# A change to a kernel

A Trainium2 kernel in raw Bass. Each change is traced through the code before it is run; then its result is given, and at the end why.

## The inputs

From the reference program:

~~~python
D_MODEL = 2048
BATCH = 1
SEQ = 512
DEPTH = 2
DEC_BATCH = 8
DEC_SEQ = 1
PAST_LEN = 512
PAGE_SIZE = 128
N_A = DEPTH // 2
N_B = DEPTH - N_A
D_POOL = D_MODEL
POOL_WINDOWS = (2, 4, 8, 16)
N_POOL_GROUPS = len(POOL_WINDOWS)
POOL_GROUP = D_POOL // N_POOL_GROUPS
POOL_BUF = max(POOL_WINDOWS) - 1
HEAD_DIM = 128
N_HEADS = D_MODEL // HEAD_DIM
N_KV = 4
GROUP_REP = N_HEADS // N_KV
D_ATT = N_HEADS * HEAD_DIM
D_KV = N_KV * HEAD_DIM
N_BRANCH = 3
CMP_LEN = 32
CMP_STRIDE = 16
SLC_BLOCK = 64
N_SEL = 8
WINDOW = 512
N_BUCKETS = 32
MAX_DISTANCE = 128
Q_BLOCK = 32
RMS_EPS = 1e-6
SCALE = HEAD_DIM ** -0.5
NEG_INF = -1e30
FORCE_SCORE = 1e9
kernel_name = 'yoco_pool_nsa_decode_step'
~~~

The reference program's inputs, by name, type and shape:

~~~text
x_prompt: float32 [1, 512, 2048]
x_sample: float32 [8, 1, 2048]
state_pool: float32 [1, 8, 15, 2048]
cache_k_cmp: float32 [40, 128, 4, 128]
cache_v_cmp: float32 [40, 128, 4, 128]
cache_k_slc: float32 [40, 128, 4, 128]
cache_v_slc: float32 [40, 128, 4, 128]
state_k_win: float32 [8, 512, 4, 128]
state_v_win: float32 [8, 512, 4, 128]
page_table: int32 [8, 4]
c_prompt: float32 [1, 2048]
c_sample: float32 [8, 2048]
g_norm: float32 [2, 2048]
w_ada: float32 [2, 2048, 6144]
b_ada: float32 [2, 6144]
w_in_a: float32 [1, 2048, 4096]
w_grp: float32 [1, 4, 512, 512]
pool_scale: float32 [1, 2048]
w_out_a: float32 [1, 2048, 2048]
g_kv: float32 [2048]
w_kv: float32 [2048, 3072]
pe_k: float32 [32, 128]
w_ck1: float32 [4096, 128]
w_ck2: float32 [128, 128]
pe_v: float32 [32, 128]
w_cv1: float32 [4096, 128]
w_cv2: float32 [128, 128]
rel_bias: float32 [32, 16]
w_in_b: float32 [1, 2048, 8240]
w_out_b: float32 [1, 2048, 2048]
g_final: float32 [2048]
~~~

## The kernel

This version passes the check below. Parts that the changes do not touch are left out, as marked.

~~~python
from contextlib import ExitStack
import numpy as np
import concourse.bass as bass
from concourse import mybir
F32 = mybir.dt.float32
F32R = mybir.dt.float32r
I32 = mybir.dt.int32
ALU = mybir.AluOpType
ACT = mybir.ActivationFunctionType
AX = mybir.AxisListType
P = 128
DM = 2048
KT = DM // P
TP, TS = 512, 8
T = TP + TS
HT = T // 2
NT = TP // P
ML = 48
NC = 9
NH, NKV, REP, HD = 16, 4, 4, 128
NBR = 3
PB = 15
WINDOWS = (2, 4, 8, 16)
NCMP = 31
CL, CS_ = 32, 16
NPG = 4
GLEN = 1025
# ... lines 28 to 30 left out
C_ID, C_ONE, C_RSUM, C_CNT, C_SELP, C_SEL19, C_OVL, C_IOTA, C_VIS, C_EPS, C_MSK, C_ROW, C_PER = 0, 128, 256, 384, 448, 480, 489, 498, 505, 506, 507, 571, 579
# ... lines 32 to 68 left out
def wait(eng, sem, value):
    if not (isinstance(value, int) and value <= 0):
        eng.wait_ge(sem, value)
class Own:
    def __init__(self, eng, sem):
        self.eng, self.sem, self.base, self.n = eng, sem, 0, 0
# ... lines 75 to 91 left out
def looped(eng, own, turns, body, head=1, tail=0):
    for i in range(head):
        own.turn(i, body)
    if turns > head + tail:
        with eng.Fori(head, turns - tail) as i:
            own.turn(i, body)
# ... lines 98 to 106 stand in the diff
    A = ins
    (y_prompt, y_sample, pool_p, k_cmp_p, v_cmp_p, k_slc_p, v_slc_p, k_win_p, v_win_p,
     pool_s, k_cmp_s, v_cmp_s, k_slc_s, v_slc_s, k_win_s, v_win_s) = outs
    with ExitStack() as ctx:
        def sem(name):
            return ctx.enter_context(nc.semaphore(name))
# ... lines 113 to 115 left out
        cursor = [BASE]
        def place(name, shape, dt=F32):
            n = int(np.prod(shape[1:])) * 4
            t = nc.alloc_sbuf_tensor_at(name, list(shape), dt, offset=cursor[0])
            cursor[0] += (n + 31) // 32 * 32
            return t
        RAW = [place(f"raw{i}", [P, 4, 256]) for i in range(4)]
        HI = [place(f"w_hi{i}", [P, 4, 256], F32R) for i in range(2)]
        LO = [place(f"w_lo{i}", [P, 4, 256], F32R) for i in range(2)]
# ... lines 125 to 131 stand in the diff
        HL = place("h_lo", [P, KT, T], F32R)
        h_end = y_at = cursor[0]
        Y = place("y", [P, KT, T])
        x_at = cursor[0]
        X = place("x", [P, KT, T])
        c_at = cursor[0]
        END = 229368
        cursor[0] = h_at
        CROW = place("c_rows", [NC, DM])
# ... lines 141 to 160 stand in the diff
        HF = [place(f"h_full{i}", [P, T]) for i in range(3)]
        RMS = nc.alloc_sbuf_tensor_at("rms", [P, T], F32, offset=cursor[0] - T * 4)
        c_norm_end = cursor[0]
# ... lines 164 to 180 stand in the diff
        RT = [place(f"resid_tmp{i}", [P, TS]) for i in range(2)]
        ZS = nc.alloc_sbuf_tensor_at("z_pool", [P, KT, T], F32, offset=x_at)
        cursor[0] = c_norm_end
        KS = place("k_slc_T", [P, NKV, T])
# ... lines 185 to 190 left out
        cursor[0] = y_at
# ... lines 192 to 196 left out
        cursor[0] = h_at
# ... lines 198 to 203 left out
        cursor[0] = c_at + TS * P * 4
# ... lines 205 to 210 left out
        cursor[0] = x_at
# ... lines 212 to 218 left out
        cursor[0] = c_at + TS * P * 4
# ... lines 220 to 224 left out
        cursor[0] = keep_end
        SZD = place("z_silu_sample", [P, NBR, NH, TS])
        QD = place("q_sample", [P, NH, TS])
        STAT = place("row_stats", [P, 16])
        GF = nc.alloc_sbuf_tensor_at("gates_T", [48, T], F32, offset=y_at)
        assert cursor[0] <= END, cursor[0]
        cursor[0] = h_at
        cursor[0] = h_at
# ... lines 233 to 240 left out
        SD = [place(f"scores_sample{i}", [P, 513]) for i in range(2)]
        SC = place("scores_cmp", [P, NCMP])
# ... lines 243 to 253 left out
        cursor[0] = x_at
# ... lines 255 to 259 left out
        cursor[0] = y_at
        cursor[0] = h_at
        YN = [place(f"y_rows{i}", [P, DM]) for i in range(5)]
        assert cursor[0] <= h_end
        def bank(name):
            return ctx.enter_context(nc.psum_tensor(name, [P, 512], F32))
        D = [bank(f"acc{i}") for i in range(4)]
        S = [bank(f"work{i}") for i in range(3)]
        O = bank("out_acc")
# ... lines 269 to 272 left out
        vc_scr = dram("vc_scr", (NCMP, NKV * P))
        gd_scr = dram("gd_scr", (NBR, P))
        bd_scr = dram("bd_scr", (P, 513))
# ... lines 276 to 282 stand in the diff
        first_done = sem("first_tile_done")
        acc_free = sem("acc_free")
        own = {e: sem(f"own_{e}") for e in ("act", "dve", "pool", "pe")}
        s_con = sem("consts_in")
        s_rows = sem("setup_rows_in")
        s_x = [sem(f"x_rows_in{i}") for i in range(2)]
        s_rel = sem("rel_in")
        s_negrow = sem("neg_row")
# ... lines 291 to 302 stand in the diff
        sq_ready = sem("square_ready")
        sq_used = sem("square_used")
        rms_ready = sem("rms_ready")
# ... lines 306 to 310 left out
        h_ready = sem("h_ready")
        s_sp = sem("state_rows_in")
        s_ut = sem("u_turned")
        s_ute = sem("u_rows_ready")
# ... lines 315 to 318 left out
        s_x0 = sem("x_first_out")
# ... lines 320 to 382 left out
        def dyn(t, i, n=1):
            return t[:, bass.ds(i, n)] if not isinstance(i, int) else t[:, i:i + n]
        def flat(ap):
            return ap.rearrange("p a n -> p (a n)")
        def cols(w, j, at, n=256):
            w = w.rearrange("(k p) n -> p k n", p=P)[:, 4 * j:4 * j + 4]
            return w[:, :, bass.ds(at, n)] if not isinstance(at, int) else w[:, :, at:at + n]
        w_a, w_oa, w_kv, w_b, w_ob = A["w_in_a"][0], A["w_out_a"][0], A["w_kv"], A["w_in_b"][0], A["w_out_b"][0]
# ... lines 391 to 394 left out
        def _(sp):
            o = Own(sp, own["pe"])
            def load(q, j, src, n=256):
                wait(sp, lo_ready, 4 * q + j - 3)
                sp.dma_start(RAW[j][:, :, 0:n], src).then_inc(raw_full[j], 16)
            def quads(q0, w, n, at=lambda i: i * 256, first=0):
                def body(i):
                    if not (isinstance(i, int) and i < first):
# ... lines 403 to 417 stand in the diff
            quads(Q_OA, w_oa, 8)
            quads(Q_KV, w_kv, 12)
            for j in range(4):
                load(Q_G, j, cols(w_b, j, 4 * DM, 48), 48)
            sp.wait_ge(w_used, 4 * Q_G)
            sp.wait_ge(s_pt, 16)
            def page_loads(i, b, free, value, cache):
                page = [sp.value_load(PTAB[0:1, bass.ds(b * NPG + t, 1)], min_val=0, max_val=cache.shape[0] - 1) for t in range(NPG)]
                wait(sp, free, value)
# ... lines 427 to 444 left out
            def state_load(i, b, state):
                src = state.rearrange("b (t p) g d -> b p t (g d)", p=P)
                src = src[bass.ds(b, 1)] if not isinstance(b, int) else src[b:b + 1]
# ... lines 448 to 473 left out
            for t in range(5):
# ... lines 475 to 478 left out
                sp.dma_start(dst, YN[t][0:rows, :]).then_inc(yn_out, 16)
            sp.wait_ge(yn_out, 80)
        @block.gpsimd
        def _(pool):
            o = Own(pool, own["pool"])
            pool.dma_start(CON[:, :], A["consts"]).then_inc(s_con, 16)
            pool.dma_start(CROW[0:1, :], A["c_prompt"]).then_inc(s_rows, 16)
            pool.dma_start(CROW[1:NC, :], A["c_sample"]).then_inc(s_rows, 16)
# ... lines 487 to 517 stand in the diff
                    pool.wait_ge(tn_ready, KT * a + k + 1)
                    wait(pool, h_ready, KT * a + k - 2)
                    tn, hf = TN[k % 2][:, TP:T], HF[k % 3][:, TP:T]
                    o(nc.gpsimd.tensor_tensor(hf, tn, AMOD[:, l, k, 1:NC], ALU.mult))
                    nc.gpsimd.tensor_tensor(hf, hf, MODT[:, ML * l + k, 1:NC], ALU.add).then_inc(hfs_ready, 1)
            pool.wait_ge(amod, 1)
            apply(0)
# ... lines 525 to 530 stand in the diff
                    pool.dma_start(b_scr[4 * n:4 * n + 4], bass.AP(tensor=g_scr.tensor, offset=4 * n * 2 * GLEN + P,
                                                                   ap=[[2 * GLEN, 4], [-1, P], [1, 512]])).then_inc(s_bscr, 16)
                else:
                    c, b = divmod(n - NH // 4, TS)
                    pool.dma_start((k_win_s, v_win_s)[c][b, 0:TP - 1], A[("state_k_win", "state_v_win")[c]][b, 1:TP]).then_inc(s_copy, 16)
            pool.wait_ge(s_ute, 4)
            pool.dma_start(pool_p[0, 0], UT[0:PB, :]).then_inc(s_uo, 16)
            pool.dma_start(pool_s[0][:, PB - 1, :], UT[PB:PB + TS, :]).then_inc(s_uo, 16)
            for i in range(2):
                o(nc.gpsimd.memset(PAD[i][:, 0:16], 0.0))
            for g, w in enumerate(WINDOWS):
                for k in range(4 * g, 4 * g + 4):
# ... lines 543 to 545 left out
                    src, step = 0, 2
                    while step < w:
                        o(nc.gpsimd.tensor_tensor(PAD[1 - src][:, 16:16 + TP], PAD[src][:, 16:16 + TP], PAD[src][:, 16 - step:16 + TP - step], ALU.add))
                        src, step = 1 - src, 2 * step
# ... lines 550 to 573 left out
            pool.wait_ge(h_ready, 2 * KT)
            for i, n in enumerate("kv"):
                pool.dma_start(W2[i][:, :], A[f"w_c{n}2"]).then_inc(s_cw, 16)
                pool.dma_start(PE_[i][:, :], A[f"pe_{n}"]).then_inc(s_cw, 16)
            for i in range(6):
# ... lines 579 to 584 stand in the diff
            pool.wait_ge(acc_free, 2 * (D_G + 1))
            for br in range(NBR):
# ... lines 587 to 596 left out
            def head_loads(i):
# ... lines 598 to 600 left out
                for br, v in enumerate((kv_out_p[3], kv_out_p[5])):
                    src = gd(v)
                    src = src[bass.ds(g, 1)] if not isinstance(g, int) else src[g:g + 1]
# ... lines 604 to 610 left out
                for u in range(6):
# ... lines 612 to 617 left out
                    else:
                        at = 0
# ... lines 620 to 648 left out
            for br in range(2):
                def probs(i, br=br):
                    for s in range(4):
# ... lines 652 to 656 left out
                        nc.gpsimd.tensor_tensor(cut(PPAD[s % 2]), cut(PTD[br]), mk, ALU.mult).then_inc(pp_ready, 1)
                looped(pool, o, 2, probs)
            pool.wait_ge(ydec, 1)
            pool.dma_start(flat(X[:, :, :]), x_scr).then_inc(s_xb, 16)
            pool.wait_ge(s_copy, 16 * (1 + 2 * TS))
            pool.wait_ge(s_uo, 32)
        @block.scalar
# ... lines 664 to 681 stand in the diff
                wait(act, sq_used, KT * r + k - 1)
                nc.scalar.activation((SQ if r else SQ0)[slot][:, :], dyn(X, k).rearrange("p o t -> p (o t)"), ACT.Square).then_inc(sq_ready, 1)
            def squares(r, i):
                for mm in range(2):
# ... lines 686 to 716 stand in the diff
                for k in range(KT + 1):
                    if k < KT:
                        act.wait_ge(tn_ready, KT * a + k + 1)
                        if a == 3:
                            nc.scalar.activation(X[:, k, :], TN[k % 2][:, :], ACT.Copy, scale=vec(3, k)).then_inc(hf_ready, 1)
# ... lines 722 to 724 left out
                        wait(act, h_ready, KT * a + k - 2)
# ... lines 726 to 744 left out
            def dense_tile(q, d, mm):
                if mm == 0:
                    act.wait_ge(first_done, d + 1)
                else:
                    act.wait_ge(w_used, 4 * q + 4)
# ... lines 750 to 753 left out
            def u_pairs(i):
                for q, j in ahead(Q_U + i):
                    hi(q, j)
# ... lines 757 to 763 stand in the diff
                    hi(q, j)
                for mm in range(2):
                    dense_tile(Q_Z + i, D_Z + i, mm)
# ... lines 767 to 773 stand in the diff
            def y_hi(n, k):
                nc.scalar.activation(HH[:, k, :], Y[:, k, :], ACT.Copy).then_inc(ys_hi, 1)
# ... lines 776 to 791 left out
            def resid_pairs(r, q0, skip):
                def body(i):
                    for q, j in ahead(q0 + i):
                        if not (skip and isinstance(i, int) and i == 7 and j == 0):
                            hi(q, j)
                        if j == 1 and not (isinstance(i, int) and i == 0):
                            squares(r, i - 1)
# ... lines 799 to 804 left out
            for i, dst in enumerate((KCF, VCF, KS, VF, KW, VF)):
                if i == 5:
                    act.wait_ge(kv_tr, 20)
                def kv_pair(pp, i=i, dst=dst):
# ... lines 809 to 811 left out
                    for mm in range(2):
                        dense_tile(q, d, mm)
                        for half in range(2):
                            to = dyn(dst, 2 * pp + mm)[:, :, half * HT:(half + 1) * HT].rearrange("p o t -> p (o t)")
# ... lines 816 to 823 left out
            def pages_out(n, slot, used=None):
# ... lines 825 to 828 left out
                for g in (1, 3):
                    act.wait_ge(ctr, 4 * n + g + 1)
                    nc.scalar.activation(RT_T[slot][:, g, :], S[1][:, :], ACT.Copy).then_inc(ctre[1], 1)
            pages_out(0, 0)
            act.wait_ge(s_pee, 4)
            def hiddens(b):
                for kv in range(2):
                    if not (isinstance(b, int) and 2 * b + kv == 15):
                        pages_out(2 * b + kv + 1, 1 - kv)
                    hidden(2 * b + kv, kv, not (isinstance(b, int) and b == 0))
            looped(act, o, TS, hiddens, 1, 1)
# ... lines 840 to 845 stand in the diff
            act.wait_ge(w_used, 4 * (Q_G + 1))
            for half in range(2):
                last = nc.scalar.activation(GF[:, half * HT:(half + 1) * HT], D[half][0:48, 0:HT], ACT.Sigmoid)
            last.then_inc(acc_free, 2)
            def exps(n, u):
# ... lines 851 to 853 left out
                else:
                    at = 0
                    for t in range(NT):
                        w = P * (t + 1)
                        last = nc.scalar.activation(PR[:, at:at + w], PR[:, at:at + w], ACT.Exp,
                                                    bias=STAT[:, t:t + 1], accum_out=STAT[:, 4 + t:5 + t])
                        at += w
                    last.then_inc(e_done, 1)
            def turned(n, u):
# ... lines 863 to 869 left out
            def heads(i):
                for s in range(17):
                    if s < 16:
                        hi(Q_H + 4 * i + (s + 1) // 4, (s + 1) % 4)
                    if s >= 3 and s % 4 in (3, 0):
                        mm, blk = (0, s // 4) if s % 4 == 3 else (1, s // 4 - 1)
                        dense_tile(Q_H + 4 * i + blk, D_H + 4 * i + blk, mm)
                        if blk == 0:
# ... lines 878 to 880 left out
                            to = dyn(QD, 2 * i + mm).rearrange("p o b -> p (o b)")
                            nc.scalar.activation(to, D[2 * mm + 1][:, TP - HT:HT], ACT.Copy, scale=SCALE).then_inc(acc_free, 1)
                        else:
# ... lines 884 to 886 left out
                            to = dyn(SZD[:, blk - 1], 2 * i + mm).rearrange("p o b -> p (o b)")
# ... lines 888 to 909 left out
            for n in range(3):
                act.wait_ge(sd_step, n + 1)
                src = (SC[:, :], SD[0][:, :], SD[1][:, :])[n]
# ... lines 913 to 921 left out
        def _(dve):
            o = Own(dve, own["dve"])
            V = nc.vector
            def lo(q, j):
                dve.wait_ge(hi_ready, 4 * q + j + 1)
# ... lines 927 to 937 stand in the diff
                    dve.wait_ge(s_t, 2 + 4 * t + k4 + 1)
                    V.tensor_copy(X[:, 4 * k4:4 * k4 + 4, t * P:t * P + n],
                                  S[k4 % 2][:, :].rearrange("p (k t) -> p k t", k=4)[:, :, 0:n]).then_inc(s_te, 1)
            for n in range(6):
                dve.wait_ge(s_t, 22 + n + 1)
# ... lines 943 to 981 stand in the diff
                        t = n % 5
                        rows = P if t < NT else TS
                        dve.wait_ge(yn_tr, n + 1)
                        V.tensor_copy(YN[t][0:rows, 512 * k4:512 * k4 + 512], S[0][0:rows, :]).then_inc(yn_ready[0], 1)
            def apply(a):
                for k in range(KT + 2):
                    if k < KT:
                        if a or k >= 2:
                            dve.wait_ge(hf_ready, KT * a + k - 1)
                            if a in (0, 2):
                                wait(dve, hfs_ready, KT * (a // 2) + k - 1)
                        V.tensor_tensor(TN[k % 2][:, :], X[:, k, :], RSTD[:, :], ALU.mult).then_inc(tn_ready, 1)
                    if a == 3 and k in (7, 11, 15, 17):
                        y_rows({7: 0, 11: 1, 15: 2, 17: 3}[k])
                    if k >= 2 and a < 3:
                        dve.wait_ge(hhi_ready, KT * a + k - 1)
                        V.tensor_tensor(HL[:, k - 2, :], HF[(k - 2) % 3][:, :], HH[:, k - 2, :].bitcast(F32), ALU.subtract).then_inc(h_ready, 1)
            apply(0)
            def los(q0, n):
                def body(i):
# ... lines 1002 to 1008 stand in the diff
            dve.wait_ge(s_ps, 1)
            for g, w in enumerate(WINDOWS):
                us = Y[:, 4 * g:4 * g + 4, TP:T]
                ps = O[:, 32 * g:32 * g + 32].rearrange("p (k b) -> p k b", k=4)
                o(V.tensor_tensor(STMP[:, :, :], ps, us, ALU.add))
                last = V.scalar_tensor_tensor(out=us, in0=STMP[:, :, :], scalar=1.0 / w, in1=us, op0=ALU.mult, op1=ALU.subtract)
# ... lines 1015 to 1021 stand in the diff
            def y_lo(n, k):
                dve.wait_ge(ys_hi, KT * n + k + 1)
                V.tensor_tensor(HL[:, k, :], Y[:, k, :], HH[:, k, :].bitcast(F32), ALU.subtract).then_inc(ys, 1)
            pooled_lo(0)
            pooled_lo(1)
            for n in range(8):
# ... lines 1028 to 1033 stand in the diff
                    else:
                        dve.wait_ge(w_used, 4 * Q_MIX + n + 1)
                    m = 2 * n + mm
# ... lines 1037 to 1045 left out
            def resid(l, q0, d0):
                def body(i):
                    for q, j in ahead(q0 + i):
                        if not (l == 1 and isinstance(i, int) and i == 7 and j == 0):
                            lo(q, j)
                    for mm in range(2):
                        m = 2 * i + mm
                        if mm == 0:
                            dve.wait_ge(first_done, d0 + i + 1)
                        else:
                            dve.wait_ge(w_used, 4 * (q0 + i) + 4)
                        x = dyn(X, m).rearrange("p o t -> p (o t)")
                        gate = dyn(MODT, m + ML * l + 2 * KT).rearrange("p o n -> p (o n)")
                        a, b = D[2 * mm], D[2 * mm + 1]
                        V.scalar_tensor_tensor(out=x[:, 0:HT], in0=a[:, 0:HT], scalar=gate[:, 0:1], in1=x[:, 0:HT], op0=ALU.mult, op1=ALU.add)
                        V.scalar_tensor_tensor(out=x[:, HT:TP], in0=b[:, 0:TP - HT], scalar=gate[:, 0:1], in1=x[:, HT:TP], op0=ALU.mult, op1=ALU.add)
                        dve.wait_ge(acc_free, 2 * (d0 + i) + mm - 1)
                        o(V.tensor_tensor(RT[mm][:, :], b[:, TP - HT:HT], gate[:, 1:NC], ALU.mult))
# ... lines 1064 to 1069 stand in the diff
            for i, src in enumerate((KCF, VCF, KS, VF, KW, VF)):
                los(Q_KV + 2 * i, 2)
                for t in range(5):
# ... lines 1073 to 1127 left out
            W_AT = [0, 1, 3, 6]
            def softmax(i, u):
# ... lines 1130 to 1139 left out
                else:
                    where = (S[1][:, 384:512], S[2][:, 0:256], S[1][:, 0:384], S[0][:, :])
                    V.memset(STAT[:, 12:13], 0.0)
                    for t in range(NT):
                        w = P * (t + 1)
                        at = W_AT[t] * P
# ... lines 1146 to 1149 left out
            def factor(i, u):
# ... lines 1151 to 1155 left out
                at = 2 * i + (br * NH + hh)
# ... lines 1157 to 1162 left out
            def turned(i, u):
# ... lines 1164 to 1267 left out
            apply(3)
        @block.tensor
        def _(pe):
# ... lines 1271 to 1282 stand in the diff
                for k4 in range(4):
                    pe.wait_ge(s_te, 4 * t + k4 + 1)
                    for k in range(4):
# ... lines 1286 to 1291 stand in the diff
                pe.wait_ge(s_te, 21 + n)
                at = (n // 3) * GLEN + (n % 3) * 512
# ... lines 1294 to 1336 stand in the diff
                    for half in range(2):
                        last = mm_(out[half][0:n, 0:HT], part[slot][:, kk, cols_], src[:, k, half * HT:(half + 1) * HT],
                                   start=(first and part is HI and src is hi_src), stop=(end and part is LO))
                return last
            def quad(q, d, j, ready=None):
                pe.wait_ge(lo_ready, 4 * q + j + 1)
                if ready is not None:
                    pe.wait_ge(ready[0], ready[1] + 4 * (j + 1))
                for mm in range(2):
                    if j == 0:
                        wait(pe, acc_free, 2 * d + mm - 1)
                    for kk in range(4):
                        last = products(D[2 * mm:2 * mm + 2], j % 2, kk, mm, HH, HL, 4 * j + kk, j == 0 and kk == 0, j == 3 and kk == 3)
                    if mm == 0 and j == 3:
                        last.then_inc(first_done, 1)
                last.then_inc(w_used, 1)
            def pairs(q0, d0, n, ready):
                def body(i):
# ... lines 1355 to 1363 stand in the diff
                for k in range(4):
                    last = tr(S[k4 % 2][0:23, P * k:P * k + P], Y[:, 4 * k4 + k, TP - PB:T], ident)
                last.then_inc(s_ut, 1)
            pe.wait_ge(s_sp, 16)
            for k in range(KT):
# ... lines 1369 to 1375 stand in the diff
                    pe.wait_ge(s_pl, g + 1)
                pe.wait_ge(lo_ready, 4 * Q_MIX + n + 1)
                for mm in range(2):
                    pe.wait_ge(acc_free, 2 * (D_MIX + n) + mm - 1)
                    for kk in range(4):
                        last = products(D[2 * mm:2 * mm + 2], n % 2, kk, mm, PHI[g % 2], PLO[g % 2], kk, kk == 0, kk == 3)
# ... lines 1382 to 1387 stand in the diff
                        quad(q0 + i, d0 + i, j, ready if isinstance(i, int) and i == 0 else None)
                        if j == 2 and not (isinstance(i, int) and i == 0):
                            for mm in range(2):
                                stat(r, 2 * (i - 1) + mm, mm)
# ... lines 1392 to 1418 left out
            def hidden(n, kv, src, peeled=False):
                wait(pe, csr, n)
                for l in range(CL):
                    at = [src[:, :, l:l + 16 * (NCMP - 1) + 1:16]]
# ... lines 1423 to 1439 left out
            for l in range(CL):
                for kv in range(2):
                    r = 64 * kv + 32 * (l % 2)
                    last = mm_(O[r:r + 1, 0:P], PET[kv][:, l:l + 1], W1[kv][:, l, :], start=(l < 2), stop=(l >= CL - 2),
                               skip_group_check=True, tile_position=(0, r))
# ... lines 1445 to 1479 left out
            def scores(i, u):
# ... lines 1481 to 1489 left out
                if br == 0:
                    at = g * NCMP
# ... lines 1492 to 1503 left out
            W_AT = [0, 1, 3, 6]
            def turn(i, u):
# ... lines 1506 to 1510 left out
                else:
                    for b, at, j in ((0, 0, 0), (1, 0, 1), (1, 3, 3), (2, 0, 2)):
                        for t in range(j, NT):
                            c = (at + t - j) * P
                            src = (W_AT[t] + j) * P
# ... lines 1516 to 1635 left out
def kernel(**inputs):
# ... lines 1637 to 1642 left out
    ins = {n: nc.dram_tensor(f"in_{n}", a.shape, mybir.dt.from_np(a.dtype), kind="ExternalInput").ap() for n, a in arrays.items()}
# ... lines 1644 to 1647 left out
~~~

## The check

Each version is built for the chip and then run in the instruction-level simulator with its race detector on. The run must end, and the outputs must be finite and agree with the reference within bounds. A version can fail by a data race, a semaphore race, a deadlock, NaN or inf, wrong values, a read of memory that it has not written, or a refusal by the build. The simulator fills memory that was never written with NaN and refuses most reads of bytes that still belong to an earlier tile.

## Change 1, to the kernel above

~~~diff
--- before.py
+++ after.py
@@ -98,9 +98,18 @@
     for i in range(turns - tail, turns):
         own.turn(i, body)
     own.ended(turns)
-Q_ADA, Q_U, Q_Z, Q_MIX, Q_OA, Q_KV, Q_G, Q_H, Q_OB = 0, 48, 56, 64, 66, 74, 86, 87, 119
+Q_U, Q_Z, Q_MIX, Q_OA, Q_KV, Q_G, Q_H, Q_OB = 0, 8, 16, 18, 26, 38, 39, 71
 D_U, D_Z, D_MIX, D_OA, D_KV, D_G, D_H, D_OB = 0, 8, 16, 24, 32, 44, 45, 77
-Q_END = 127
+Q_END = 79
+N_SEC, SEC = 6, 32
+N_FIRST = 2 * SEC
+RING0, RING = 12, 4
+def ada_tile_at(n):
+    s, r = divmod(n, SEC)
+    if n < N_FIRST:
+        return s, r // KT, r % KT, n % RING0, n // RING0 + 1
+    b = (n - N_FIRST) % RING
+    return s, r // KT, r % KT, b, (N_FIRST - 1 - b) // RING0 + 1 + (n - N_FIRST) // RING + 1
 def ahead(q):
     return [(q, 1), (q, 2), (q, 3), (q + 1, 0)]
 def build(nc, ins, outs):
@@ -125,7 +134,7 @@
         CON = place("consts", [P, NCONST])
         MODT = place("modT", [P, 2 * ML, NC])
         AMOD = place("a_mod", [P, 2, KT, NC])
-        VECT = place("vecT", [P, 80])
+        VECT = place("vecT", [P, 176])
         PTAB = place("page_tab", [1, 32], I32)
         h_at = cursor[0]
         HH = place("h_hi", [P, KT, T], F32R)
@@ -141,20 +150,19 @@
         CSIL = place("c_silu", [NC, DM])
         XN = [place(f"x_nat{i}", [P, DM]) for i in range(2)]
         VEC = place("vec_rows", [80, P])
+        BROW = place("b_ada_rows", [96, P])
         RELA = place("rel_rows", [33, NH])
         ONEH = place("onehots", [33, 2 * GLEN])
         GROW = place("bias_rows", [NH, 2 * GLEN])
+        SQ0 = [place(f"squares_x{i}", [P, T]) for i in range(2)]
         assert cursor[0] <= h_end
+        cursor[0] = c_at + 7 * T * 4
+        ADA = [place(f"ada{i}", [P, 4, 256]) for i in range(RING)]
+        CTF = place("c_cols", [P, KT, 32])
+        assert cursor[0] <= (END - 2112) // 32 * 32
         cursor[0] = y_at
-        CST = place("c_split", [P, KT, P], F32R)
-        CTF = place("c_cols", [P, KT, NC])
-        MROW = place("mod_rows", [19, 2, 256])
-        RAW += [place(f"raw{i}", [P, 4, 256]) for i in range(4, 8)]
-        SQ0 = [place(f"squares_x{i}", [P, T]) for i in range(2)]
+        ADA += [place(f"ada{i}", [P, 4, 256]) for i in range(RING, RING0)]
         assert cursor[0] <= x_at
-        cursor[0] = c_at
-        HI += [place(f"w_hi{i}", [P, 4, 256], F32R) for i in range(2, 4)]
-        LO += [place(f"w_lo{i}", [P, 4, 256], F32R) for i in range(2, 4)]
         cursor[0] = c_at
         SQ = [place(f"squares{i}", [P, T]) for i in range(2)]
         TN = [place(f"normed{i}", [P, T]) for i in range(2)]
@@ -164,17 +172,19 @@
         RSTD = nc.alloc_sbuf_tensor_at("rstd", [P, T], F32, offset=(END - 2112) // 32 * 32)
         c_top = (END - 2112) // 32 * 32
         assert cursor[0] <= c_top
+        MROW0 = nc.alloc_sbuf_tensor_at("mod_rows0", [P, 512], F32, offset=c_norm_end - T * 4)
+        MROW1 = nc.alloc_sbuf_tensor_at("mod_rows1", [P, 512], F32, offset=c_top)
         cursor[0] = c_at
         PHI = [place("pooled_hi0", [P, 4, T], F32R)]
         PLO = [place("pooled_lo0", [P, 4, T], F32R)]
         PHI += [place("pooled_hi1", [P, 4, T], F32R)]
         PLO += [place("pooled_lo1", [P, 4, T], F32R)]
         assert cursor[0] <= END, cursor[0]
-        cursor[0] = c_at + 2 * 4 * T * 4
-        SPN = place("state_rows", [TS * PB, DM])
+        SPN = nc.alloc_sbuf_tensor_at("state_rows", [TS * PB, DM], F32, offset=x_at)
+        cursor[0] = c_at + DM * 4
         PAD = [place(f"window_sum{i}", [P, 16 + TP]) for i in range(2)]
         STMP = place("sample_tmp", [P, 4, TS])
-        assert cursor[0] <= END, cursor[0]
+        assert cursor[0] <= c_norm_end, cursor[0]
         UT = nc.alloc_sbuf_tensor_at("u_rows", [23, DM], F32, offset=c_at)
         cursor[0] = c_at
         cursor[0] = c_at + 2 * T * 4
@@ -276,7 +286,10 @@
         bcd_scr = dram("bcd_scr", (P, NCMP))
         ident = CON[:, C_ID:C_ID + P]
         ones = CON[:, C_ONE:C_ONE + P]
-        raw_full = [sem(f"raw_full{i}") for i in range(8)]
+        raw_full = [sem(f"raw_full{i}") for i in range(4)]
+        a_full = [sem(f"ada_full{i}") for i in range(RING0)]
+        a_used = sem("ada_used")
+        ms_ready = sem("mod_rows_ready")
         hi_ready = sem("hi_ready")
         lo_ready = sem("lo_ready")
         w_used = sem("w_used")
@@ -291,12 +304,9 @@
         s_t = sem("setup_transposed")
         s_te = sem("setup_copied")
         s_csil = sem("c_silu_done")
-        s_cz = sem("c_split_zero")
-        s_cs = sem("c_split_done")
+        s_cz = sem("c_cols_zero")
         s_gscr = sem("bias_rows_out")
         s_bscr = sem("bias_tables_out")
-        mr_ready = sem("mod_rows_ready")
-        s_brow = [sem(f"b_row_in{i}") for i in range(2)]
         tr_done = sem("mod_turned")
         mt_ready = sem("mod_ready")
         amod = sem("a_mod_ready")
@@ -403,15 +413,23 @@
                         for j in range(4):
                             load(q0 + i, j, cols(w, j, at(i)))
                 looped(sp, o, n, body)
-            for l in range(2):
-                def ada(i, l=l):
-                    for s in range(2):
-                        for j in range(4):
-                            wait(sp, lo_ready, 4 * (2 * i + s + 24 * l) + j - 7)
-                            sp.dma_start(RAW[4 * s + j][:, :, :], cols(A["w_ada"][l], j, (2 * i + s) * 256)).then_inc(raw_full[4 * s + j], 16)
-                looped(sp, o, 12, ada)
-            quads(Q_U, w_a, 8)
-            quads(Q_Z, w_a, 8, lambda i: DM + i * 256)
+            def ada_load(n):
+                s, half, k, b, _ = ada_tile_at(n)
+                wait(sp, a_used, n + 1 - (RING0 if n < N_FIRST else RING))
+                src = A["w_ada"][s // 3][P * k:P * k + P, DM * (s % 3):DM * (s % 3) + DM]
+                src = src.rearrange("p (g h n) -> p g h n", g=4, h=2)[:, :, half, :]
+                sp.dma_start(ADA[b][:, :, :], src).then_inc(a_full[b], 16)
+            for n in range(N_FIRST):
+                if n == N_FIRST - 8:
+                    for j in range(4):
+                        load(Q_U, j, cols(w_a, j, 0))
+                ada_load(n)
+            for q in range(16):
+                for j in range(4):
+                    if q < 15:
+                        load(Q_U + q + 1, j, cols(w_a, j, (q + 1) * 256))
+                    ada_load(N_FIRST + 8 * q + 2 * j)
+                    ada_load(N_FIRST + 8 * q + 2 * j + 1)
             for g in range(4):
                 for c in range(2):
                     load(Q_MIX + g // 2, 2 * (g % 2) + c, cols(A["w_grp"][0][g], 0, 256 * c))
@@ -487,31 +505,19 @@
             for v, src in enumerate((A["g_norm"][0:1], A["g_norm"][1:2], A["g_kv"].rearrange("(o n) -> o n", o=1),
                                      A["g_final"].rearrange("(o n) -> o n", o=1), A["pool_scale"])):
                 pool.dma_start(VEC[KT * v:KT * v + KT, :], src.rearrange("o (k p) -> (o k) p", p=P)).then_inc(s_rows, 16)
+            pool.dma_start(BROW[:, :], A["b_ada"].rearrange("l (k p) -> (l k) p", p=P)).then_inc(s_rows, 16)
             pool.dma_start(RELA[0:32, :], A["rel_bias"]).then_inc(s_rel, 16)
             pool.dma_start(ONEH[:, :], A["onehots"]).then_inc(s_rel, 16)
             pool.dma_start(PTAB[:, :], A["page_table"].rearrange("b n -> (b n)").rearrange("(o n) -> o n", o=1)).then_inc(s_pt, 16)
-            nc.gpsimd.memset(CST[:, :, :].bitcast(F32), 0.0).then_inc(s_cz, 1)
+            nc.gpsimd.memset(CTF[:, :, :], 0.0).then_inc(s_cz, 1)
             for t in range(5):
                 if t >= 2:
                     pool.wait_ge(s_t, 2 + 4 * (t - 1))
                 src = A["x_prompt"][0][t * P:(t + 1) * P] if t < NT else A["x_sample"].rearrange("b s d -> (b s) d")
                 pool.dma_start(XN[t % 2][0:src.shape[0], :], src).then_inc(s_x[t % 2], 16)
-            pool.dma_start(SPN[:, :], A["state_pool"][0].rearrange("b t d -> (b t) d")).then_inc(s_sp, 16)
             pool.wait_ge(s_te, 2 + 20 + 6)
             pool.dma_start(g_scr, GROW[:, :]).then_inc(s_gscr, 16)
             pool.wait_ge(s_gscr, 16)
-            def b_rows(l):
-                def body(i):
-                    for s in range(2):
-                        p = 2 * i + s + 24 * l
-                        wait(pool, tr_done, p - 1)
-                        b = A["b_ada"][l:l + 1]
-                        at = (2 * i + s) * 256
-                        b = b[:, bass.ds(at, 256)] if not isinstance(at, int) else b[:, at:at + 256]
-                        pool.dma_start(MROW[18:19, s, :], b).then_inc(s_brow[s], 16)
-                return body
-            for l in range(2):
-                looped(pool, o, 12, b_rows(l))
             def apply(a):
                 l = (0, None, 1)[a]
                 for k in range(KT):
@@ -525,6 +531,8 @@
             pool.dma_start(x_scr, flat(X[:, :, :])).then_inc(s_x0, 16)
             pool.dma_start(c_scr, bass.AP(tensor=g_scr.tensor, offset=GLEN + 481, ap=[[2 * GLEN, NH], [-16, NCMP], [1, TP]])).then_inc(s_bscr, 16)
             pool.dma_start(pool_s[0][:, 0:PB - 1, :], A["state_pool"][0][:, 1:PB, :]).then_inc(s_copy, 16)
+            pool.wait_ge(s_x0, 16)
+            pool.dma_start(SPN[:, :], A["state_pool"][0].rearrange("b t d -> (b t) d")).then_inc(s_sp, 16)
             for n in range(NH // 4 + 2 * TS):
                 pool.wait_ge(w_used, 4 * Q_U + n + 1)
                 if n < NH // 4:
@@ -579,6 +587,7 @@
                 kv_rows(i)
             pool.wait_ge(cout, 18)
             pool.dma_start(vc_scr, VCP[:, :, :].rearrange("p g d -> p (g d)")).then_inc(s_vcp, 16)
+            pool.wait_ge(amod, 2)
             apply(2)
             pool.wait_ge(tn_ready, 3 * KT)
             pool.dma_start(x_scr, flat(X[:, :, :])).then_inc(s_xs, 16)
@@ -664,18 +673,15 @@
         def _(act):
             o = Own(act, own["act"])
             def hi(q, j):
-                act.wait_ge(raw_full[j], 16 * (q - 23))
+                act.wait_ge(raw_full[j], 16 * (q + 1))
                 wait(act, w_used, 4 * q + j - 1)
                 nc.scalar.activation(HI[j % 2][:, :, :], RAW[j][:, :, :], ACT.Copy).then_inc(hi_ready, 1)
-            act.wait_ge(s_rows, 16 * 7)
+            act.wait_ge(s_rows, 16 * 8)
             nc.scalar.activation(CSIL[:, :], CROW[:, :], ACT.Silu).then_inc(s_csil, 1)
-            act.wait_ge(s_te, 2)
-            act.wait_ge(s_cz, 1)
-            nc.scalar.activation(CST[:, :, 0:NC], CTF[:, :, :], ACT.Copy).then_inc(s_cs, 1)
-            def mod_rows(p, s):
-                act.wait_ge(w_used, 4 * p + 4)
-                wait(act, tr_done, p - 1)
-                nc.scalar.activation(MROW[0:18, s, :], D[s][0:18, 0:256], ACT.Copy).then_inc(mr_ready, 1)
+            def mod_rows(s):
+                act.wait_ge(a_used, SEC * (s + 1))
+                wait(act, tr_done, s)
+                nc.scalar.activation((MROW0 if s < 2 else MROW1)[:, :], S[2][:, :], ACT.Copy).then_inc(ms_ready, 1)
             def square(r, k, slot):
                 if r:
                     act.wait_ge(acc_free, 2 * (0, D_OA, D_OB)[r] + k + 1)
@@ -686,31 +692,17 @@
                     square(r, 2 * i + mm, mm)
             def rms(r):
                 act.wait_ge(sq_used, KT * (r + 1))
-                bank, to = (S, RMS) if r else ((O, S[2]), RSTD)
+                bank, to = (S, RMS) if r else (D, RSTD)
                 for half in range(2):
                     last = nc.scalar.activation(to[:, half * HT:(half + 1) * HT], bank[half][:, 0:HT], ACT.Sqrt,
                                                 scale=1.0 / DM, bias=CON[:, C_EPS:C_EPS + 1])
                 last.then_inc(rms_ready, 1)
-            def ada(l, i0=0, stats=False):
-                def body(i):
-                    i = i + i0
-                    for s in range(2):
-                        p = 2 * i + s + 24 * l
-                        for j in range(4):
-                            act.wait_ge(raw_full[4 * s + j], 16 * (i + 12 * l + 1))
-                            wait(act, w_used, 4 * p + j - 3)
-                            nc.scalar.activation(HI[j][:, :, :], RAW[4 * s + j][:, :, :], ACT.Copy).then_inc(hi_ready, 1)
-                            if j == 1 and not (isinstance(p, int) and p == 0):
-                                mod_rows(p - 1, 1 - s)
-                            if j == 2 and stats:
-                                square(0, 2 * i + s, s)
-                return body
-            looped(act, o, 12, ada(0))
             act.wait_ge(s_te, 22)
-            looped(act, o, 8, ada(1, 0, True), 1, 1)
+            for k in range(KT):
+                square(0, k, k % 2)
+            mod_rows(0)
             rms(0)
-            looped(act, o, 4, ada(1, 8))
-            mod_rows(47, 1)
+            mod_rows(1)
             hi(Q_U, 0)
             def apply(a):
                 l = (0, None, 1, None)[a]
@@ -757,7 +749,10 @@
                 for mm in range(2):
                     dense_tile(Q_U + i, D_U + i, mm)
                     evac(dyn(Y, 2 * i + mm).rearrange("p o t -> p (o t)"), mm)
-            looped(act, o, 8, u_pairs)
+            for i in range(8):
+                u_pairs(i)
+                if i % 4 == 3:
+                    mod_rows(2 + i // 4)
             act.wait_ge(s_x0, 16)
             def z_pairs(i):
                 for q, j in ahead(Q_Z + i):
@@ -767,7 +762,10 @@
                     for half, h in enumerate(halves(dyn(ZS, 2 * i + mm).rearrange("p o t -> p (o t)"))):
                         last = nc.scalar.activation(h, D[2 * mm + half][:, 0:HT], ACT.Silu)
                     last.then_inc(acc_free, 1)
-            looped(act, o, 8, z_pairs)
+            for i in range(8):
+                z_pairs(i)
+                if i % 4 == 3:
+                    mod_rows(4 + i // 4)
             def pooled_hi(g):
                 wait(act, w_used, 4 * Q_MIX + 2 * (g - 1))
                 nc.scalar.activation(PHI[g % 2][:, :, :], Y[:, 4 * g:4 * g + 4, :], ACT.Copy).then_inc(s_ph, 1)
@@ -840,6 +838,7 @@
             for kv in range(2):
                 hidden(16 + kv, kv, True)
             act.wait_ge(cw2, 18)
+            act.wait_ge(amod, 2)
             apply(2)
             for q, j in ahead(Q_G):
                 hi(q, j)
@@ -927,11 +926,10 @@
                 V.tensor_tensor(LO[j % 2][:, :, :], RAW[j][:, :, :], HI[j % 2][:, :, :].bitcast(F32), ALU.subtract).then_inc(lo_ready, 1)
             V.memset(RELA[32:33, :], NEG).then_inc(s_negrow, 1)
             dve.wait_ge(s_t, 1)
-            V.tensor_copy(VECT[:, :], S[0][:, 0:80]).then_inc(s_te, 1)
+            V.tensor_copy(VECT[:, :], S[0][:, 0:176]).then_inc(s_te, 1)
             dve.wait_ge(s_t, 2)
-            V.tensor_copy(flat(CTF[:, :, :]), S[1][:, 0:KT * NC]).then_inc(s_te, 1)
-            dve.wait_ge(s_cs, 1)
-            V.tensor_tensor(CST[:, :, NC:2 * NC], CTF[:, :, :], CST[:, :, 0:NC].bitcast(F32), ALU.subtract).then_inc(s_cs, 1)
+            dve.wait_ge(s_cz, 1)
+            V.tensor_copy(CTF[:, :, 0:NC], S[1][:, 0:KT * NC].rearrange("p (k n) -> p k n", n=NC)).then_inc(s_te, 1)
             for t in range(5):
                 n = P if t < NT else TS
                 for k4 in range(4):
@@ -943,39 +941,26 @@
                 at = (n // 3) * GLEN + (n % 3) * 512
                 w = min(512, GLEN - (n % 3) * 512)
                 V.tensor_copy(GROW[:, at:at + w], S[n % 2][0:NH, 0:w]).then_inc(s_te, 1)
-            def mod_out(p, s):
-                dve.wait_ge(tr_done, p + 1)
-                V.tensor_copy(dyn(MODT, 2 * p, 2), S[s][:, 0:2 * NC].rearrange("p (a n) -> p a n", a=2)).then_inc(mt_ready, 1)
+            def mod_out(s):
+                dve.wait_ge(tr_done, s + 1)
+                bias = VECT[:, 80 + KT * s:80 + KT * s + KT].rearrange("p (g j) -> p j g", g=4)
+                V.tensor_tensor(MODT[:, KT * s:KT * s + KT, :].rearrange("p (g j) n -> p j g n", g=4),
+                                S[0][:, :].rearrange("p (j g n) -> p j g n", j=4, g=4)[:, :, :, 0:NC],
+                                bias.unsqueeze(3).broadcast_to([P, 4, 4, NC]), ALU.add).then_inc(mt_ready, 1)
+            def scales(l):
+                dve.wait_ge(mt_ready, 3 * l + 2)
+                o(V.tensor_scalar(AMOD[:, l, :, :], MODT[:, ML * l + KT:ML * l + 2 * KT, :], 1.0, None, ALU.add))
+                V.tensor_tensor(AMOD[:, l, :, :], AMOD[:, l, :, :],
+                                VECT[:, KT * l:KT * l + KT].unsqueeze(2).broadcast_to([P, KT, NC]), ALU.mult).then_inc(amod, 1)
             def rstd(r):
                 dve.wait_ge(rms_ready, r + 1)
                 V.reciprocal(RSTD[:, :], (RMS if r else RSTD)[:, :]).then_inc(rstd_ready, 1)
                 dve.wait_ge(rstd_ready, r + 1)
-            def ada(l, i0=0, stats=False):
-                def body(i):
-                    i = i + i0
-                    for s in range(2):
-                        p = 2 * i + s + 24 * l
-                        for j in range(4):
-                            dve.wait_ge(hi_ready, 4 * p + j + 1)
-                            V.tensor_tensor(LO[j][:, :, :], RAW[4 * s + j][:, :, :], HI[j][:, :, :].bitcast(F32), ALU.subtract).then_inc(lo_ready, 1)
-                            if j == 2 and not (isinstance(p, int) and p == 0):
-                                mod_out(p - 1, 1 - s)
-                return body
-            looped(dve, o, 12, ada(0))
-            looped(dve, o, 8, ada(1, 0, True), 1, 1)
+            mod_out(0)
             rstd(0)
-            looped(dve, o, 4, ada(1, 8))
-            mod_out(47, 1)
+            mod_out(1)
+            scales(0)
             lo(Q_U, 0)
-            dve.wait_ge(mt_ready, 48)
-            last = None
-            for l in range(2):
-                if last is not None:
-                    o(last)
-                o(V.tensor_scalar(AMOD[:, l, :, :], MODT[:, ML * l + KT:ML * l + 2 * KT, :], 1.0, None, ALU.add))
-                last = V.tensor_tensor(AMOD[:, l, :, :], AMOD[:, l, :, :],
-                                       VECT[:, KT * l:KT * l + KT].unsqueeze(2).broadcast_to([P, KT, NC]), ALU.mult)
-            last.then_inc(amod, 1)
             def y_rows(k4):
                 for n in range(5 * k4, 5 * k4 + 5):
                     if n % 2 == 0:
@@ -1002,7 +987,15 @@
                     for q, j in ahead(q0 + i):
                         lo(q, j)
                 looped(dve, o, n, body)
-            los(Q_U, 8)
+            def los_mods(q0, turned):
+                for i in range(8):
+                    for q, j in ahead(q0 + i):
+                        lo(q, j)
+                        if i in turned and j == 1:
+                            mod_out(turned[i])
+                            if turned[i] == 4:
+                                scales(1)
+            los_mods(Q_U, {4: 2})
             for k4 in range(4):
                 dve.wait_ge(s_ut, k4 + 1)
                 V.tensor_copy(UT[:, 512 * k4:512 * k4 + 512], S[k4 % 2][0:23, :]).then_inc(s_ute, 1)
@@ -1015,7 +1008,7 @@
                 if g < 3:
                     o(last)
             last.then_inc(s_pooled_s, 1)
-            los(Q_Z, 8)
+            los_mods(Q_Z, {0: 3, 4: 4})
             def pooled_lo(g):
                 dve.wait_ge(s_ph, g + 1)
                 V.tensor_tensor(PLO[g % 2][:, :, :], Y[:, 4 * g:4 * g + 4, :], PHI[g % 2][:, :, :].bitcast(F32), ALU.subtract).then_inc(s_pl, 1)
@@ -1028,6 +1021,8 @@
                 if n in (2, 4):
                     pooled_lo(n // 2 + 1)
                 lo(Q_MIX + (n + 1) // 4, (n + 1) % 4)
+                if n == 1:
+                    mod_out(5)
                 for mm in range(2):
                     if mm == 0:
                         dve.wait_ge(first_done, D_MIX + n + 1)
@@ -1064,6 +1059,7 @@
                         V.tensor_tensor(x[:, TP:T], x[:, TP:T], RT[mm][:, :], ALU.add).then_inc(acc_free, 1)
                 return body
             dve.wait_ge(s_x1, 16)
+            dve.wait_ge(mt_ready, 6)
             looped(dve, o, 8, resid(0, Q_OA, D_OA))
             rstd(1)
             apply(1)
@@ -1271,12 +1267,28 @@
             o = Own(pe, own["pe"])
             mm_, tr = nc.tensor.matmul, nc.tensor.transpose
             pe.wait_ge(s_con, 16)
-            pe.wait_ge(s_rows, 16 * 7)
-            tr(S[0][:, 0:80], VEC[:, :], ident[0:80, 0:80]).then_inc(s_t, 1)
+            pe.wait_ge(s_rows, 16 * 8)
+            tr(S[0][:, 0:80], VEC[:, :], ident[0:80, 0:80])
+            tr(S[0][:, 80:176], BROW[:, :], ident[0:96, 0:96]).then_inc(s_t, 1)
             pe.wait_ge(s_csil, 1)
             for k in range(KT):
                 last = tr(S[1][:, NC * k:NC * k + NC], CSIL[:, P * k:P * k + P], ident[0:NC, 0:NC])
             last.then_inc(s_t, 1)
+            def ada_tile(n):
+                s, half, k, b, filled = ada_tile_at(n)
+                pe.wait_ge(a_full[b], 16 * filled)
+                if n % SEC == 0:
+                    wait(pe, ms_ready, s)
+                for g in range(4):
+                    last = mm_(S[2][32 * g:32 * g + 32, 256 * half:256 * half + 256], CTF[:, k, :], ADA[b][:, g, :],
+                               start=(k == 0), stop=(k == KT - 1), skip_group_check=True)
+                last.then_inc(a_used, 1)
+            def mod_turn(s):
+                pe.wait_ge(ms_ready, s + 1)
+                wait(pe, mt_ready, s)
+                for j in range(4):
+                    last = tr(S[0][:, P * j:P * j + P], (MROW0 if s < 2 else MROW1)[:, P * j:P * j + P], ident)
+                last.then_inc(tr_done, 1)
             for t in range(5):
                 rows = P if t < NT else TS
                 pe.wait_ge(s_x[t % 2], 16 * (t // 2 + 1))
@@ -1286,6 +1298,8 @@
                         at = (4 * k4 + k) * P
                         last = tr(S[k4 % 2][:, P * k:P * k + rows], XN[t % 2][0:rows, at:at + P], ident[0:rows, 0:rows])
                     last.then_inc(s_t, 1)
+                    for n in range(2):
+                        ada_tile(8 * t + 2 * k4 + n)
             pe.wait_ge(s_rel, 32)
             pe.wait_ge(s_negrow, 1)
             for n in range(6):
@@ -1294,43 +1308,19 @@
                 w = min(512, GLEN - (n % 3) * 512)
                 mm_(S[n % 2][0:NH, 0:w], RELA[:, :], ONEH[:, at:at + w], start=True, stop=True).then_inc(s_t, 1)
             pe.wait_ge(s_te, 28)
-            pe.wait_ge(s_cs, 2)
-            def turn_rows(p, i, s, l):
-                pe.wait_ge(mr_ready, p + 1)
-                pe.wait_ge(s_brow[s], 16 * (i + 1 + 12 * l))
-                wait(pe, mt_ready, p - 1)
-                for h in range(2):
-                    last = mm_(S[s][:, NC * h:NC * h + NC], MROW[0:19, s, P * h:P * h + P],
-                               CON[0:19, C_SEL19:C_SEL19 + NC], start=True, stop=True)
-                last.then_inc(tr_done, 1)
             def stat(r, k, par):
                 pe.wait_ge(sq_ready, KT * r + k + 1)
                 first, end = isinstance(k, int) and k == 0, isinstance(k, int) and k == KT - 1
                 for half in range(2):
-                    last = mm_(((S if r else (O, S[2]))[half])[:, 0:HT], ones, (SQ if r else SQ0)[par][:, half * HT:(half + 1) * HT], start=first, stop=end)
+                    last = mm_(((S if r else D)[half])[:, 0:HT], ones, (SQ if r else SQ0)[par][:, half * HT:(half + 1) * HT], start=first, stop=end)
                 last.then_inc(sq_used, 1)
-            def ada(l, i0=0, stats=False):
-                def body(i):
-                    i = i + i0
-                    for s in range(2):
-                        p = 2 * i + s + 24 * l
-                        wait(pe, mr_ready, p - 1)
-                        for j in range(4):
-                            pe.wait_ge(lo_ready, 4 * p + j + 1)
-                            for kk in range(4):
-                                k = 4 * j + kk
-                                mm_(D[s][:, 0:256], CST[:, k, :], HI[j][:, kk, :], start=(k == 0), stop=False)
-                                last = mm_(D[s][:, 0:256], CST[:, k, :], LO[j][:, kk, :], start=False, stop=(k == KT - 1))
-                            last.then_inc(w_used, 1)
-                            if j == 1 and not (isinstance(p, int) and p == 0):
-                                turn_rows(p - 1, i - 1 + s, 1 - s, l)
-                            if j == 3 and stats:
-                                stat(0, 2 * i + s, s)
-                return body
-            looped(pe, o, 12, ada(0))
-            looped(pe, o, 8, ada(1, 0, True), 1, 1)
-            looped(pe, o, 4, ada(1, 8))
-            turn_rows(47, 11, 1, 1)
+            mod_turn(0)
+            for k in range(KT):
+                stat(0, k, k % 2)
+                for n in range(40 + 3 * k // 2, 40 + 3 * (k + 1) // 2):
+                    ada_tile(n)
+            mod_turn(1)
+            pe.wait_ge(rms_ready, 1)
             def products(out, slot, kk, mm, hi_src, lo_src, k, first, end, n=P):
                 cols_ = slice(mm * P, mm * P + n)
                 for part, src in ((HI, hi_src), (HI, lo_src), (LO, hi_src)):
@@ -1355,9 +1345,16 @@
                     for j in range(4):
                         quad(q0 + i, d0 + i, j, ready if isinstance(i, int) and i == 0 else None)
                 looped(pe, o, n, body)
-            pairs(Q_U, D_U, 8, (h_ready, 0))
+            def pairs_mods(q0, d0, n0, ready, turned):
+                for i in range(8):
+                    for j in range(4):
+                        quad(q0 + i, d0 + i, j, ready if i == 0 else None)
+                        for n in range(2):
+                            ada_tile(n0 + 8 * i + 2 * j + n)
+                        if i in turned and j == 0:
+                            mod_turn(turned[i])
+            pairs_mods(Q_U, D_U, N_FIRST, (h_ready, 0), {4: 2})
             pe.wait_ge(acc_free, 16)
-            pe.wait_ge(rms_ready, 1)
             for k4 in range(4):
                 if k4 >= 2:
                     pe.wait_ge(s_ute, k4 - 1)
@@ -1369,7 +1366,8 @@
                 last = mm_(O[:, 8 * k:8 * k + 8], SPN[:, P * k:P * k + P], CON[0:TS * PB, C_SELP + 8 * (k // 4):C_SELP + 8 * (k // 4) + 8],
                            start=True, stop=True)
             last.then_inc(s_ps, 1)
-            pairs(Q_Z, D_Z, 8, None)
+            pe.wait_ge(s_ute, 4)
+            pairs_mods(Q_Z, D_Z, N_FIRST + 64, None, {0: 3, 4: 4})
             for n in range(8):
                 g = n // 2
                 if n % 2 == 0:
@@ -1382,6 +1380,8 @@
                     if mm == 0:
                         last.then_inc(first_done, 1)
                 last.then_inc(w_used, 1)
+                if n == 0:
+                    mod_turn(5)
             def resid_pairs(r, q0, d0, ready):
                 def body(i):
                     for j in range(4):
~~~

### Trace

1. Hunks in order.
- Header: new Q_ numbers, `N_SEC, SEC = 6, 32`, `N_FIRST` = 64, rings 12 and 4, `ada_tile_at`.
- `VECT` grows to 176 columns. `BROW` and `SQ0` go to the h region. `ADA` 0..3 and `CTF` sit at c_at + 7*T*4, `ADA` 4..11 at y_at.
- `MROW0` lies on the `RMS` bytes, `MROW1` on the `RSTD` bytes. `SPN` moves to x_at.
- Semaphores: `a_full`, `a_used`, `ms_ready` are new. `s_cs`, `mr_ready`, `s_brow` go.
- SP: `ada_load(n)` for 192 tiles, interleaved with the w_a quads.
- Pool: loads `BROW`, zeroes `CTF`, loads `SPN` after `s_x0`, drops `b_rows`, adds an `amod` 2 wait.
- ACT: `hi` count, `mod_rows(s)` out of `S[2]`, squares and rms before Q_U, the statistics bank becomes `D`.
- DVE: `VECT` and `CTF` copies, `mod_out(s)`, `scales(l)`, `los_mods`.
- PE: `BROW` transpose, `ada_tile` into `S[2]`, `mod_turn` into `S[0]`, tiles woven into the x transposes, the statistics and the quads.

2. Ring arithmetic. Tile 0 gives slot 0, filled 1. Tile 63 gives slot 3, filled 6. Tile 64 gives b = 0 and (63-0)//12+1+0+1 = 7. Slot 0 was filled by tiles 0, 12, 24, 36, 48 and 60, six times, so 7 is right. SP waits `a_used` >= 61 for tile 64, and that is tile 60 used. Tile 191 gives b = 3 and 6+31+1 = 38, against 6+32 = 38 fills. The ring counts close.

3. Space. The h region holds 8192+8192+16384+512+512+64+8224+8224+4160 = 54464 bytes, below 66560. `ADA` 4..11 takes 32768 of the 33280 bytes of Y. `ADA` 0..3 and `CTF` end at c_at + 14560 + 16384 + 2048 = c_at + 32992. BASE and NCONST are not printed, so that total cannot be formed.

4. PSUM accumulation. A section runs half 0, k 0..15, then half 1, k 0..15, into `S[2][32g:32g+32, 256*half:...]`. The Trainium skill's PSUM page says a start clears the bits of the bank in the written quadrants, not the data. Half 1's start comes after half 0 is complete and no later matmul adds to half 0, so its data stays. M = 32 fills one quadrant per g. This closes.

5. Is `CTF` complete before tile 0 reads it? DVE counts `s_te` to 1 for `VECT` and to 2 for `CTF`. PE at t=0, k4=0 runs `pe.wait_ge(s_te, 4 * t + k4 + 1)`, which is 1, then four transposes, then `ada_tile(0)`. That tile waits `a_full[0]` >= 16, and `wait(pe, ms_ready, 0)` emits nothing. No wait for `s_te` >= 2 comes before tiles 0 and 1. On time, the Pool memset precedes the issue of the `XN` loads, so the copy probably ends long before `s_x[0]` arrives. That is timing and no semaphore orders it. An unordered pair stands here; k4=1 waits 2 and covers tiles 2 onward.

6. Section change inside the x loop. PE issues `ada_tile(8 * t + 2 * k4 + n)`. Middle trip t=2, k4=1: tiles 18 and 19, no section wait. t=3, k4=3: tiles 30 and 31, and section 0 ends. t=4, k4=0: the transpose raises `s_t`, then tile 32. `divmod(32, 32)` gives s = 1, r = 0, so `if n % SEC == 0: wait(pe, ms_ready, s)` becomes a wait for `ms_ready` >= 1.

7. Who raises `ms_ready`? Only `mod_rows`, on ACT. ACT's order is the Silu, `act.wait_ge(s_te, 22)`, sixteen `square(0, k, k % 2)`, then `mod_rows(0)`. No call stands earlier; the definitions between the Silu and this wait issue nothing. Can `s_te` reach 22 while PE stands at tile 32? DVE has made 2 setup copies, 16 for t=0..3 and one for t=4, k4=0: 19. The 20th needs `s_t` >= 2+16+1+1 = 20, raised by PE's transposes at t=4, k4=1, which are queued behind tile 32. PE waits for ACT, ACT waits for DVE's copies, DVE waits for PE. The cycle is closed and depends on no timing.

8. The same pair once more, as if step 7 were absent. After the relation matmuls PE runs `mod_turn(0)`, waiting `ms_ready` >= 1, before `stat(0, 0, 0)`. ACT's `square(0, 2, 0)` waits `sq_used` >= 1, which only `stat` raises, and `mod_rows(0)` follows all sixteen squares. ACT stops at k=2 and PE at `mod_turn(0)`: a second cycle.

9. Remaining places. `mod_rows(2)` writes `MROW1` over `RSTD`. It waits `a_used` >= 96, behind Q_U quads that waited on `h_ready`, so apply(0) has read `RSTD`. `MROW0` shares bytes with `HF[2]`; `scales(0)` and apply(0) follow `mod_out(1)`, which waits `tr_done` 2. This closes.
`S[0]` before the u-row transposes: DVE runs `mod_out(2)` before later `lo` calls that PE waits for. This closes.
`SPN` on X is loaded after `s_x0` reached 16, and `s_sp` gates its reader. `mod_turn(3)` comes after `s_ute` >= 4. In the Q_U loop `mod_rows(2)` needs 64+32 tiles, which PE has issued after i=3, and tile 96 waits `ms_ready` >= 3, given after `u_pairs(3)`. That pairing is balanced, unlike the first section.

10. Weighing. The unordered `CTF` read of tiles 0 and 1 comes earlier in program order, but the two accesses are probably far apart in time, so whether it is reported is uncertain. The wait of tile 32 on `ms_ready` >= 1 against ACT's `s_te` >= 22 stops every schedule, with a second cycle behind it. The forecast is a hang with PE at tile 32, ACT at 22 and DVE waiting for `s_t` 20; a race report on `CTF` is the second possibility.

Verdict before the run: it deadlocks (chance of passing: 2 in 100).

### Result

The version failed with a data race.

~~~text
RaceCondition: Single-core race (core 0)
READ(c_cols_81) without proper synchronization with prior op WRITE(c_cols_81) which is Pool instruction #17, but this READ is only synchronized with Pool instructions through #4.
Prior Instruction I-2321 :  PL Memset out=[dt.float32@c_cols_81_set:[[512, 128], [1, 512]]] mode=Const constant=0  update:S[c_cols_zero]++1
Current Instruction I-7018 :  PE Matmult wait:S[ada_full0]>=16 out=[dt.float32@work2_set:[[512, 32], [1, 256]]] in=[dt.float32@ada0_77_set:[[1024, 128], [1, 256]], dt.float32@c_cols_81_set:[[512, 128], [1, 32]]] start_tensor_calc=True stop_tensor_calc=False tile_size=(128, 32) tile_position=(0, 0) 
~~~

## Trying a fix

Step 5 found it: `c_cols_81` is `CTF`, PE Matmult I-7018 is tile 0, and Pool #17 is the memset; PE was synchronized with Pool only through #4. PE needs `s_te` >= 2. The cycles of steps 7 and 8 need `mod_rows(0)` before `s_te` >= 22.

~~~diff
--- before.py
+++ after.py
@@ -698,8 +698,8 @@
                                                 scale=1.0 / DM, bias=CON[:, C_EPS:C_EPS + 1])
                 last.then_inc(rms_ready, 1)
+            mod_rows(0)
             act.wait_ge(s_te, 22)
             for k in range(KT):
                 square(0, k, k % 2)
-            mod_rows(0)
             rms(0)
             mod_rows(1)
@@ -1290,4 +1290,5 @@
                     last = tr(S[0][:, P * j:P * j + P], (MROW0 if s < 2 else MROW1)[:, P * j:P * j + P], ident)
                 last.then_inc(tr_done, 1)
+            pe.wait_ge(s_te, 2)
             for t in range(5):
                 rows = P if t < NT else TS
~~~

`s_te` 2 follows the DVE copy, which waited `s_cz`, so tile 0 is ordered behind memset and copy. ACT's early `mod_rows(0)` needs only tiles 0 to 31, so tile 32 and `mod_turn(0)` can proceed without the squares. No count or space changes. The main risk is `PAD`, now on the bytes of `PHI[0]` and `PLO[0]`: its ordering rests on unprinted waits. `PLO[1]` against `MROW1` depends on unprinted sizes. A pass is more likely than not. Chance of passing: 70 in 100.

The patched version passed the check.

The run confirms that the patched version is ordered and ends; it was not run on a chip. The wait cures the race but also holds the first transposes of `XN`, which need `s_te` 1; directly before `ada_tile` it would leave those transposes free. "The cycles of steps 7 and 8 need" is too strong: PE could instead hold tile 32, the tiles behind it and `mod_turn(0)` until its sixteen `stat(0, k, k % 2)` calls are issued. One `stat` would not be enough, because `mod_rows(0)` stood after `square(0, 15, 1)`, which waits for `sq_used` >= 14. No run tested the `mod_rows(0)` move alone.

## Why change 1 failed

A matmul operand needs an ordering behind every earlier writer of the bytes it reads, and a semaphore that reports another operand's load does not supply it unless that semaphore also comes after those writers. Tile 0 waited for `a_full[0]`, which reports the load of `ADA[0]`, and the transposes before it for `s_te` 1, which reports the copy of `VECT`; neither comes after the memset of `CTF` or the copy into it. Before the change `act.wait_ge(s_te, 2)` and `act.wait_ge(s_cz, 1)` guarded the split, and `pe.wait_ge(s_cs, 2)` held PE's first weight matmul.

The rule comes from the message and from the Trainium skill's overview, which calls unsynchronised concurrent access to the same memory a real hazard. A chip could therefore read unfinished columns; whether timing would hide it is not run.

The trace in hindsight. Step 5 found the pair and step 10 ranked it wrongly. Step 5 judged that the memset "precedes the issue of the `XN` loads" and that the copy "probably ends long before `s_x[0]` arrives". Elapsed time was weighed, although the check looks for an ordering. Its own line, "no semaphore orders it", already decided the case: tile 0 is reached at t=0, k4=0, long before tile 32 at t=4, k4=0.

Steps 7 and 8 recount correctly. Both cycles follow from the printed code, but no run reached them: the first run ended at the race, and the patched version has neither. There ACT calls `mod_rows(0)` before it waits for `s_te` 22, so `ms_ready` 1 depends on tiles 0 to 31 and on no later copy or square.

To carry over. When matmuls are woven into an earlier loop, check from the first trip on that every writer of each operand is ordered before the read. A pair with no ordering that is reached first ranks above a later certain deadlock, however far apart in time the accesses seem.
